# A change to a kernel

A Trainium2 kernel in raw Bass. Each change is traced through the code before it is run; then its result is given, and at the end why.

## The inputs

From the reference program:

~~~python
D_MODEL = 1024
BATCH = 1
SEQ = 128
DEPTH = 2
DEC_BATCH = 1
DEC_SEQ = 128
PAST_LEN = 128
GRID_W = 64
ROPE_BASE = 10000.0
HEAD_DIM = 64
A_HEADS = 6
A_KV_HEADS = 2
A_GROUP = A_HEADS // A_KV_HEADS
WINDOW = 128
WBLK = 128
B_HEADS = 4
NA_KH = 8
NA_KW = 16
C_HEADS = 6
C_Q_RANK = 256
C_KV_RANK = 128
C_NOPE = 64
C_ROPE = 32
C_V = 64
MIX_W = (A_HEADS + B_HEADS + C_HEADS) * HEAD_DIM
IN_WIDTHS = (A_HEADS * HEAD_DIM, A_KV_HEADS * HEAD_DIM, A_KV_HEADS * HEAD_DIM,
             B_HEADS * HEAD_DIM, B_HEADS * HEAD_DIM, B_HEADS * HEAD_DIM,
             C_Q_RANK, C_KV_RANK, C_ROPE)
IN_COLS = sum(IN_WIDTHS)
HEAD_SCALE = HEAD_DIM ** -0.5
C_SCALE = (C_NOPE + C_ROPE) ** -0.5
QBLK = 128
N_EXPERTS = 64
TOP_K = 6
MOE_GROUPS = 8
MOE_TOPK_GROUPS = 4
D_EXPERT = 256
D_SHARED = 256
ROUTED_SCALE = 2.5
MOE_BLK = 128
NEG = -1e30
EPS = 1e-6
kernel_name = "hybrid_dit_prefix_step"
~~~

The reference program's inputs, by name, type and shape:

~~~text
x_prompt: float32 [1, 128, 1024]
x_sample: float32 [1, 128, 1024]
cache_a_k: float32 [1, 2, 128, 2, 64]
cache_a_v: float32 [1, 2, 128, 2, 64]
cache_b_k: float32 [1, 2, 128, 4, 64]
cache_b_v: float32 [1, 2, 128, 4, 64]
cache_c_kv: float32 [1, 2, 128, 128]
cache_c_krope: float32 [1, 2, 128, 32]
c: float32 [1, 1024]
c_ctx: float32 [1024]
norm1_g: float32 [2, 1024]
norm2_g: float32 [2, 1024]
w_ada: float32 [2, 1024, 6144]
b_ada: float32 [2, 6144]
w_in: float32 [2, 1024, 1824]
a_sink: float32 [2, 6]
b_rpb: float32 [2, 4, 15, 31]
c_q_norm_g: float32 [2, 256]
c_w_uq: float32 [2, 256, 576]
c_kv_norm_g: float32 [2, 128]
c_w_ukv: float32 [2, 128, 768]
w_out: float32 [2, 1024, 1024]
router_w: float32 [2, 1024, 64]
router_bias: float32 [2, 64]
exp_w_gate: float32 [2, 64, 1024, 256]
exp_w_up: float32 [2, 64, 1024, 256]
exp_w_down: float32 [2, 64, 256, 1024]
sh_w_gate: float32 [2, 1024, 256]
sh_w_up: float32 [2, 1024, 256]
sh_w_down: float32 [2, 256, 1024]
final_norm_g: float32 [1024]
~~~

## The kernel

This version passes the check below. Parts that the changes do not touch are left out, as marked.

~~~python
from contextlib import ExitStack
import numpy as np
import concourse.bass as bass
from concourse import mybir
F32 = mybir.dt.float32
BF16 = mybir.dt.bfloat16
I32 = mybir.dt.int32
ALU = mybir.AluOpType
ACT = mybir.ActivationFunctionType
AX = mybir.AxisListType
P = 128
DEPTH, D, T = 2, 1024, 128
KD = D // P
NG = 2
HD, NH = 64, 16
A_H, A_KV, B_H, C_H = 6, 2, 4, 6
A_GROUP = A_H // A_KV
CQ, CKV, CR, CN = 256, 128, 32, 64
CD = CN + CR
WIDTHS = (A_H * HD, A_KV * HD, A_KV * HD, B_H * HD, B_H * HD, B_H * HD, CQ, CKV, CR)
OFF = [sum(WIDTHS[:i]) for i in range(len(WIDTHS) + 1)]
O_QA, O_KA, O_VA, O_QB, O_KB, O_VB, O_CQ, O_CKV, O_KR, IN_COLS = OFF
NZ = IN_COLS // 4
HEAD_SCALE = HD ** -0.5
C_SCALE = CD ** -0.5
GRID_W, NA_KH, NA_KW = 64, 8, 16
# ... lines 27 to 29 left out
E, TOP_K, GROUPS, TOP_G, DE = 64, 6, 8, 4, 256
# ... lines 31 to 50 left out
def chunk_loads():
    loads = []
    for i, (kind, u) in enumerate(ORDER):
        if i == LOOP:
            loads += [(part, -1, e) for part in PARTS for e in range(2)]
        loads += [(part, i, e) for part in PARTS for e in range(FEW[kind])]
    return loads
LOADS = chunk_loads()
LIGHT = min(u for kind, u in ORDER if kind == "Q")
# ... lines 60 to 65 stand in the diff
V_B, V_N1, V_N2, V_QG, V_C, V_F, V_ROWS = 0, 48, 56, 64, 66, 82, 90
C_ROT64, C_ROT32, C_MASK, C_ID, C_UP = 0, 64, 96, 224, 352
# ... lines 68 to 70 left out
    row, col = (t // GRID_W).astype(np.float32), (t % GRID_W).astype(np.float32)
    k = np.zeros((P, C_COLS), np.float32)
    for at, dim in ((C_ROT64, HD), (C_ROT32, CR)):
# ... lines 74 to 93 left out
    for kind, u in ORDER:
# ... lines 95 to 99 left out
def backbone(nc, I, consts, skew, rows, O):
    y_prompt, y_sample, new_ak, new_av, new_bk, new_bv, new_ckv, new_kr = O
    ctx = ExitStack()
    with ctx:
        def sb(name, shape, dt=F32):
            return ctx.enter_context(nc.sbuf_tensor(name, shape, dt))
        def carve(buf):
            at = [0]
            def view(shape, parts=P):
                n = int(np.prod(shape))
                v = buf[0:parts, at[0]:at[0] + n]
                at[0] += n
                assert at[0] <= buf.shape[1]
                if len(shape) == 1:
                    return v
                names = "abcd"[:len(shape)]
                return v.rearrange(f"p ({' '.join(names)}) -> p {' '.join(names)}", **dict(zip(names, shape)))
            return view
# ... lines 118 to 122 left out
        ht = sb("ht", [P, KD, NG * T])
        wide = sb("wide", [P, NG, D])
        z = sb("z", [P, NG, IN_COLS])
        h2 = z[:].rearrange("p t c -> p (t c)")[:, 0:NG * D].rearrange("p (t d) -> p t d", t=NG)
# ... lines 127 to 134 left out
        modl = sb("modl", [P, DEPTH, 48, NG])
# ... lines 136 to 140 left out
        shr = sb("shr", [P, NG * E])
        w_uq = sb("w_uq", [P, 2, C_H * CD])
        w_ukv = sb("w_ukv", [P, C_H * 2 * HD])
        w_router = sb("w_router", [P, KD, E])
        rbias = sb("rbias", [P, E])
        kvg = sb("kvg", [P, CKV])
        sink = sb("sink", [P, NH])
        nsink = sb("nsink", [P, NH])
        cache = sb("cache", [P, 2 * A_KV * HD + 2 * B_H * HD + CKV + CR])
# ... lines 150 to 164 stand in the diff
        cqt = lat([2, NG, T])
        ckvt = lat([KEYT, T])
        qc = lat([NG, C_H, CD])
        pt = carve(pt_buf)([2, 512])
        nmax = sb("nmax", [P, NH])
# ... lines 170 to 176 stand in the diff
        lg = route_view([NG, E])
        mask = route_view([NG, E])
        top8 = route_view([NG, GROUPS, 8])
        gsc = route_view([NG, GROUPS])
        g8 = route_view([NG, GROUPS])
# ... lines 182 to 219 left out
        x1g = kt_buf[:, 0:KD * NG * T].rearrange("p (c n) -> p c n", c=KD)
        row16, row1 = rdiag[0:16, 0, :], rdiag[0:1, 1, :]
        by_expert = ada_sb[0:E, 0:4 * T]
        beyond = rdiag[:].rearrange("p g n -> p (g n)")[0:E, 0:2 * T]
        ps = ctx.enter_context(nc.psum_tensor("ps", [P, 8, 512], F32))
        ident = tbl[:, C_ID:C_ID + P]
        xview = ps[:, 0:4, :].rearrange("p b (c n) -> p (b c) n", c=2)
        cache_ak, cache_av = cache[:, 0:128], cache[:, 128:256]
        cache_bk, cache_bv = cache[:, 256:512], cache[:, 512:768]
        cache_ckv, cache_kr = cache[:, 768:896], cache[:, 896:928]
# ... lines 230 to 232 left out
        ada_first = [1, 1 + len(ada_late[0])]
        ada_at = [[(2, 4, 5), (7, 8, 9)], [(4, 6, 8)]]
# ... lines 235 to 254 left out
        s_sp = sem("s_sp")
        s_set = sem("s_set")
# ... lines 257 to 264 stand in the diff
                 "tt", "sa", "y0", "y1", "ya", "yb", "added", "x2",
                 "htn", "fin", "fin_t", "fin_c", "cval")
        S = {n: sem("s_" + n) for n in names}
# ... lines 268 to 283 left out
        def landed(l, n):
            c = chunk_of(l, n)
            upto = [LOADS[j] for m in range(l) for j in range(len(LOADS)) if chunk_of(m, j) == c]
            upto += [LOADS[j] for j in range(n + 1) if chunk_of(l, j) == c]
# ... lines 288 to 297 stand in the diff
                return cache_av[:, o:o + HD] if key_tile == 2 else z[:, key_tile, O_VA + o:O_VA + o + HD]
            if h < A_H + B_H:
# ... lines 300 to 344 stand in the diff
            sp.dma_start(wide[:, 0, :], I["x_prompt"][0]).then_inc(s_x, 16)
            sp.dma_start(wide[:, 1, :], I["x_sample"][0]).then_inc(s_x, 16)
            for l in range(DEPTH):
                for lo, src in ((V_B, I["b_ada"][l].rearrange("(r p) -> r p", p=P)),
# ... lines 349 to 354 left out
                    sp.dma_start(vec_rows[lo:lo + src.shape[0], l, :], src).then_inc(s_vec, 16)
            done = 0
            for l in range(DEPTH):
                w_in, w_out = I["w_in"][l], I["w_out"][l]
                es = entries[l]
                for i, ent in enumerate(es):
                    q = slots[l][ent]
                    dst = ring[:, q, :]
# ... lines 363 to 448 left out
        def _(pool):
            def small_loads(l):
                for dst, src in ((w_uq[:], I["c_w_uq"][l].rearrange("(k p) n -> p k n", p=P)),
                                 (w_ukv[:], I["c_w_ukv"][l]),
# ... lines 453 to 459 stand in the diff
                                 (cache_bv, I["cache_b_v"][0, l].rearrange("t h d -> t (h d)")),
                                 (cache_ckv, I["cache_c_kv"][0, l]),
                                 (cache_kr, I["cache_c_krope"][0, l])):
                    pool.dma_start(dst, src).then_inc(s_small, 16)
            def bias_table(l):
                for h in range(B_H):
                    for r in range(3):
# ... lines 467 to 469 left out
                        src = I["b_rpb"][l, h, rr:rr + 1, :].to_broadcast([GRID_W, RPB_C])
                        pool.dma_start(out, src).then_inc(s_skew1, 16)
# ... lines 472 to 474 left out
            pool.memset(sink[:], NEG).then_inc(s_set, 1)
# ... lines 476 to 481 left out
            for l in range(DEPTH):
                pool.wait_ge(S["ms"], 2 * l + 1)
                pool.tensor_tensor(rs[:], ms[:], mhalf[:, 0:NG], ALU.pow).then_inc(S["rs"], 1)
                if l == 0:
                    pool.wait_ge(s_skew0, 16)
# ... lines 487 to 493 stand in the diff
                        src = bass.AP(skew.tensor, skew.offset + rr * BB + NA_KW - 1,
                                      [[BW, GRID_W], [3 * BB, B_H], [1, GRID_W]])
                        pool.dma_start(bias_b[r * GRID_W:(r + 1) * GRID_W, :, c * GRID_W:(c + 1) * GRID_W],
                                       src).then_inc(s_bias, 16)
                pool.wait_ge(S["stat_d"], l + 1)
                pool.tensor_tensor(rst[:], st[:], mhalf[:, 0:4], ALU.pow).then_inc(S["stat_r"], 1)
                pool.wait_ge(S["z_d"], 4 * l + 2)
# ... lines 501 to 504 left out
                pool.dma_start(new_kr[0, l], z[:, 0, O_KR:IN_COLS]).then_inc(s_out, 16)
                pool.wait_ge(S["lat_d"], l + 1)
                pool.dma_start(new_ckv[0, l], z[:, 0, O_CKV:O_KR]).then_inc(s_out, 16)
# ... lines 508 to 514 stand in the diff
                pool.wait_ge(s_shift, 16 * (l + 1))
                pool.wait_ge(s_out, 96 * (l + 1))
                for t in range(NG):
                    pool.wait_ge(S["h2_a"], 2 * l + t + 1)
                    pool.tensor_tensor(h2[:, t, :].rearrange("p (b c a) -> p c a b", b=KD, c=KD),
                                       wide[:, t, :].rearrange("p (c a b) -> p c a b", b=KD, c=KD),
                                       shift_rows.rearrange("p (c g a b) -> p g c a b", g=NG, b=KD, c=KD)[:, t],
                                       ALU.add).then_inc(S["h2"], 1)
# ... lines 523 to 533 left out
        def _(pe):
# ... lines 535 to 584 left out
            for l in range(DEPTH):
# ... lines 586 to 622 left out
                for i in range(KEYT):
                    src = cache_ckv if i == 2 else z[:, i, O_CKV:O_KR]
                    last = pe.transpose(ps[:, 1, i * T:(i + 1) * T], src, ident)
                last.then_inc(S["kcq_t"], 1)
                pe.wait_ge(S["z_d"], 4 * l + 4)
# ... lines 628 to 630 left out
                pe.wait_ge(S["kcq_c"], 2 * l + 2)
                half = C_H * CD // 2
                for t in range(NG):
                    for n in range(2):
                        for c in range(2):
# ... lines 636 to 673 stand in the diff
                    tiles = (0,) if t == 0 else (1, 2)
# ... lines 675 to 689 stand in the diff
                def weighted_values(n):
                    t, h0, nh = score_groups[n]
# ... lines 692 to 711 stand in the diff
                scores(1)
                for n in range(NSG):
                    if n == 5:
                        pe.wait_ge(S["row_c"], l + 1)
# ... lines 716 to 743 stand in the diff
                    for i, at in enumerate(ada_at[l]):
# ... lines 745 to 756 stand in the diff
                def norm2_of(k):
# ... lines 758 to 761 left out
                    pe.wait_ge(S["x1g"], KD * l + k + 1)
# ... lines 763 to 765 left out
                    if k == KD - 1:
                        last.then_inc(S["logit"], 1)
                for c in range(KD):
# ... lines 769 to 774 stand in the diff
                    last.then_inc(S["y_mm"], 1)
# ... lines 776 to 778 left out
                for t in range(NG):
# ... lines 780 to 782 left out
                    last.then_inc(S["h2_t"], 1)
# ... lines 784 to 966 left out
        def _(act):
            own = [0]
            def then(ins):
                own[0] += 1
                ins.then_inc(s_act, 1)
                act.wait_ge(s_act, own[0])
# ... lines 973 to 981 left out
            for l in range(DEPTH):
                mod = modl[:, l]
                squares(S["x2"] if l else S["xt_c"], 4 * (l - 1))
                if l == 0:
                    act.wait_ge(S["cols_c"], 1)
                    act.activation(ctanh[:].rearrange("p a b -> p (a b)"), colsl[:, 0, V_C:V_C + 2 * KD], ACT.Tanh,
                                   scale=0.5).then_inc(S["ctanh"], 1)
                act.wait_ge(S["hn"], 2 * l + 1)
                act.wait_ge(S["mod"], 2 * l + 1)
                for c in range(4, KD):
                    for g in range(NG):
                        last = act.activation(ht[:, c, g * T:(g + 1) * T], ht[:, c, g * T:(g + 1) * T], ACT.Identity,
                                              scale=gs1[:, c, g:g + 1], bias=mod[:, c, g:g + 1])
# ... lines 995 to 1002 left out
                for t in range(NG):
                    act.wait_ge(S["z_mm"] if t == 0 else S["win_mm"], l + 1 if t == 0 else NWIN * (l + 1))
                    act.activation(z[:, t, NZ:2 * NZ], ps[:, 4 * t + 1, 0:NZ], ACT.Copy).then_inc(S["z_a"], 1)
                act.wait_ge(S["lat_d"], l + 1)
                for t in range(NG):
                    act.activation(z[:, t, 3 * NZ:O_CQ], ps[:, 4 * t + 3, 0:O_CQ - 3 * NZ], ACT.Copy)
                    act.activation(z[:, t, O_KR:IN_COLS], ps[:, 4 * t + 3, O_KR - 3 * NZ:NZ], ACT.Copy)\
                        .then_inc(S["z_a"], 1)
# ... lines 1011 to 1020 stand in the diff
                    act.wait_ge(S["nmax"], NSG * l + n + 1)
                    if n >= 2:
                        act.wait_ge(S["p_t"], NSG * l + n - 1)
# ... lines 1024 to 1029 stand in the diff
                    if n >= 2:
                        act.wait_ge(S["pv"], NSG * l + n - 1)
# ... lines 1032 to 1054 stand in the diff
                    act.activation(wide[:, c // 4, o:o + 256], xt[:, c, :], ACT.Square).then_inc(S["sq"], 1)
                act.wait_ge(S["lg"], l + 1)
                act.activation(score[:].rearrange("p a b -> p (a b)"), lg[:].rearrange("p a b -> p (a b)"), ACT.Tanh,
                               scale=0.5).then_inc(S["rtanh"], 1)
                for t in range(NG):
                    act.wait_ge(S["h2_t"], 2 * l + t + 1)
                    act.activation(wide[:, t, :].rearrange("p (h n) -> p h n", h=2), ps[:, 2 + 2 * t:4 + 2 * t, :], ACT.Copy,
                                   scale=rs[:, t:t + 1]).then_inc(S["h2_a"], 1)
# ... lines 1063 to 1107 left out
        def _(dve):
            own = [0]
            def then(ins):
                own[0] += 1
                ins.then_inc(s_dve, 1)
                dve.wait_ge(s_dve, own[0])
# ... lines 1114 to 1155 left out
            def ada_add(n):
                al, third = ([ada_early] + ada_late[0] + ada_late[1])[n]
                dve.wait_ge(S["ada_t"], n + 1)
                lo = 16 * third
                dve.tensor_tensor(modl[:, al, lo:lo + 16, :].rearrange("p (q j) g -> p j q g", q=4),
                                  ps[:, 6, :].rearrange("p (j q r) -> p j q r", j=4, q=4)[:, :, :, 0:NG],
                                  colsl[:, al, V_B + lo:V_B + lo + 16].rearrange("p (q j) -> p j q", q=4).unsqueeze(3)
                                  .to_broadcast([P, 4, 4, NG]), ALU.add).then_inc(S["ada_add"], 1)
# ... lines 1164 to 1170 left out
            dve.wait_ge(S["ada_add"], 1)
            gains(0, gs1, 8, V_N1)
            done = xdone = 0
            for l in range(DEPTH):
# ... lines 1175 to 1179 left out
                norm(2 * l + 1, 5, gs1, 0, mod)
                dve.wait_ge(S["stat_a"], l + 1)
                dve.tensor_scalar(st[:, 0:2], st[:, 0:2], 1.0 / CQ, EPS, ALU.mult, ALU.add)
                dve.tensor_scalar(st[:, 2:4], st[:, 2:4], 1.0 / CKV, EPS, ALU.mult, ALU.add).then_inc(S["stat_d"], 1)
# ... lines 1184 to 1190 stand in the diff
                for t in range(NG):
                    dve.tensor_scalar(z[:, t, O_CQ:O_CKV], ps[:, 4 * t + 3, O_CQ - 3 * NZ:O_CKV - 3 * NZ],
                                      rst[:, t:t + 1], None, ALU.mult)
                    last = dve.scalar_tensor_tensor(z[:, t, O_CKV:O_KR],
# ... lines 1195 to 1205 left out
                dve.wait_ge(S["z_d"], 4 * l + 4)
                dve.wait_ge(S["z_a"], 4 * l + 4)
                def rotate(x, at, width, heads, signal=None):
                    cos = tbl[:, at:at + width].unsqueeze(1).to_broadcast([P, heads, width])
                    sin = tbl[:, at + width:at + 2 * width].unsqueeze(1).to_broadcast([P, heads, width])
                    tmp = [rtmp[:, i, 0:heads * width].rearrange("p (h w) -> p h w", h=heads) for i in range(4)]
                    dve.tensor_tensor(tmp[0], x[:, :, 0, :], cos, ALU.mult)
                    dve.tensor_tensor(tmp[1], x[:, :, 1, :], sin, ALU.mult)
                    dve.tensor_tensor(tmp[2], x[:, :, 1, :], cos, ALU.mult)
                    then(dve.tensor_tensor(tmp[3], x[:, :, 0, :], sin, ALU.mult))
                    dve.tensor_tensor(x[:, :, 0, :], tmp[0], tmp[1], ALU.subtract)
                    last = dve.tensor_tensor(x[:, :, 1, :], tmp[2], tmp[3], ALU.add)
                    if signal is None:
                        then(last)
# ... lines 1220 to 1226 stand in the diff
                                             .rearrange("p (t n) -> p t n", t=NG),
                                             cols[:, V_QG + c:V_QG + c + 1], None, ALU.mult)
# ... lines 1229 to 1285 stand in the diff
                    for i, at in enumerate(ada_at[l]):
                        if n == at[-1] + 1:
# ... lines 1288 to 1297 stand in the diff
                    for g in range(NG):
                        o = (c // 4) * 256 + g * T
# ... lines 1300 to 1302 left out
                    last.then_inc(S["x1"], 1)
                    dve.wait_ge(S["x1"], KD * l + c + 1)
# ... lines 1305 to 1307 left out
                    last.then_inc(S["x1g"], 1)
# ... lines 1309 to 1449 left out
                    dve.tensor_copy(xexp[:, E:E + XU], urow[0:1, XU:2 * XU]).then_inc(S["more"], 1)
# ... lines 1451 to 1526 left out
def kernel(**inputs):
# ... lines 1528 to 1537 left out
    skew = nc.dram_tensor("skew", (B_H, 3, BB), F32, kind="Internal").ap()
# ... lines 1539 to 1543 left out
~~~

## The check

Each version is built for the chip and then run in the instruction-level simulator with its race detector on. The run must end, and the outputs must be finite and agree with the reference within bounds. A version can fail by a data race, a semaphore race, a deadlock, NaN or inf, wrong values, a read of memory that it has not written, or a refusal by the build. The simulator fills memory that was never written with NaN and refuses most reads of bytes that still belong to an earlier tile.

## Change 1, to the kernel above

~~~diff
--- before.py
+++ after.py
@@ -60,6 +60,9 @@
 PLACE = list(range(LIGHT)) + list(range(LIGHT + 2, E)) + [LIGHT, LIGHT + 1]
 KEYT = 3
 KH = A_KV + B_H + C_H
+PAIRS = A_GROUP + B_H // 2
+QSLOTS, KSLOTS = PAIRS + C_H, 1 + B_H // 2 + C_H
+TURN = (0, 1, 2, 11, 3, 4, 5, 10, 6, 13, 7, 12, 8, 15, 9, 14)
 BW = GRID_W + 2 * (NA_KW - 1)
 BB = 6144
 RPB_R, RPB_C = 2 * NA_KH - 1, 2 * NA_KW - 1
@@ -150,15 +153,15 @@
         bias_b = sb("bias_b", [P, B_H, T])
         st = sb("st", [P, 4])
         rst = sb("rst", [P, 4])
-        kc_buf = sb("kc_buf", [P, KEYT * C_H * CD])
+        route_buf = sb("route_buf", [P, KEYT * C_H * CD])
         vc_buf = sb("vc_buf", [P, KEYT * C_H * HD])
         heads = sb("heads", [P, 2 * CHUNK])
-        qt_buf, pr_buf, pt_buf = heads[:, 0:2048], heads[:, 2048:3072], heads[:, 3072:4096]
+        qt_buf, pt_buf = heads[:, 0:QSLOTS * NG * T], heads[:, QSLOTS * NG * T:QSLOTS * NG * T + 1024]
         kt_buf = sb("kt_buf", [P, KEYT * KH * T])
-        kc = carve(kc_buf)([KEYT, C_H, CD])
         vc = carve(vc_buf)([KEYT, C_H, HD])
-        qt = carve(qt_buf)([NH, T])
-        kt = carve(kt_buf)([KEYT, KH, T])
+        qt = carve(qt_buf)([QSLOTS, NG, T])
+        kt = carve(kt_buf)([KEYT, KSLOTS, T])
+        pr_buf = kt_buf[:, KEYT * KSLOTS * T:]
         pr = carve(pr_buf)([2, 512])
         rtmp = carve(pr_buf)([4, 256])
         lat = carve(ht[:].rearrange("p a b -> p (a b)"))
@@ -170,7 +173,7 @@
         sums = sb("sums", [P, NH])
         esink = sb("esink", [P, NH])
         rden = sb("rden", [P, NH])
-        route_view, plan_view = carve(kc_buf), carve(vc_buf)
+        route_view, plan_view = carve(route_buf), carve(vc_buf)
         score = route_view([NG, E])
         selv = route_view([NG, E])
         repl = route_view([NG, E])
@@ -257,8 +260,8 @@
         s_dve, s_act, s_pool = sem("s_dve"), sem("s_act"), sem("s_pool")
         names = ("xt_t", "xt_c", "vec_t", "cols_c", "ctanh", "csilu", "ada_mm", "ada_c", "ada_t", "ada_add", "win_mm", "mod", "sq", "ssq", "ms", "zl_mm", "rs", "rdiag", "rs_mm",
                  "hn", "ht_d", "ht_a", "z_mm", "z_d", "z_a", "stat_d", "stat_a", "stat_r", "lat_d", "kcq_t",
-                 "kcq_c", "qkv_mm", "qkv_c", "rope", "qk_t", "qk_d", "qk_a", "s_mm", "nmax", "prob", "p_t", "pt_c",
-                 "pv", "esum", "esink", "o", "o_t", "ot_c", "y_mm", "x1", "x1g", "h2_t", "h2_a", "h2", "row_t", "row_c", "shr_mm", "shr", "logit", "lg", "rtanh",
+                 "kcq_c", "qkv_mm", "qc_c", "v_mm", "v_c", "kn_mm", "kn_c", "rope", "qk_t", "qk_d", "qk_a", "s_mm", "nmax", "prob", "norm", "p_t", "pt_c",
+                 "pv", "ot_d", "ot_a", "y_mm", "x1", "x1g", "h2_t", "h2_a", "h2", "row_t", "row_c", "shr_mm", "shr", "logit", "lg", "rtanh",
                  "mask", "pos_mm", "cnt_mm", "key", "key_mm", "ohr", "exp_t", "exp_c", "xid_mm", "unit_mm", "nb", "cum_mm", "inr",
                  "one_t", "oneh", "ext_mm", "plan", "more", "we", "units", "sh_mm",
                  "sh_th", "sh_a", "sh_t", "sht_c", "sel", "sw", "ga", "gb", "xga", "xgb", "gl", "gu", "th", "a",
@@ -288,10 +291,11 @@
             return 16 * sum(i >= 0 for part, i, e in upto)
         def ada_count(ent):
             return [e for es in entries for e in es if e[0] == "ada"].index(ent) + 1
-        score_groups = [(0, h, 4) for h in range(0, NH, 4)] + [(1, h, 2) for h in range(0, NH, 2)]
+        score_groups = [(0, i, 4) for i in range(0, NH, 4)] + [(1, i, 2) for i in range(0, NH, 2)]
         NSG = len(score_groups)
-        def key_head(h):
-            return h // A_GROUP if h < A_H else h - A_H + A_KV
+        def has_sink(n):
+            t, h0, nh = score_groups[n]
+            return any(h < A_H for h in TURN[h0:h0 + nh])
         def value_of(h, key_tile):
             if h < A_H:
                 o = HD * (h // A_GROUP)
@@ -300,45 +304,48 @@
                 o = HD * (h - A_H)
                 return cache_bv[:, o:o + HD] if key_tile == 2 else z[:, key_tile, O_VB + o:O_VB + o + HD]
             return vc[:, key_tile, h - A_H - B_H, :]
-        def query_of(h, t):
+        def place_of(h):
             if h < A_H:
-                return z[:, t, O_QA + h * HD:O_QA + (h + 1) * HD]
+                j, a = divmod(h, A_GROUP)
+                return slice(HD * j, HD * (j + 1)), a, 0
             if h < A_H + B_H:
-                o = O_QB + (h - A_H) * HD
-                return z[:, t, o:o + HD]
-            return qc[:, t, h - A_H - B_H, :]
-        def key_of(kh, key_tile):
-            if kh < A_KV:
-                return cache_ak[:, kh * HD:(kh + 1) * HD] if key_tile == 2 else \
-                    z[:, key_tile, O_KA + kh * HD:O_KA + (kh + 1) * HD]
-            if kh < A_KV + B_H:
-                o = (kh - A_KV) * HD
-                return cache_bk[:, o:o + HD] if key_tile == 2 else z[:, key_tile, O_KB + o:O_KB + o + HD]
-            return kc[:, key_tile, kh - A_KV - B_H, :]
-        def dim_of(h):
-            return HD if h < A_H + B_H else CD
-        q_sets = [[("q", t, h) for h in range(0, NH, 4)] for t in range(NG)]
-        k_sets = [("k", kt_, h) for kt_ in range(KEYT) for h in range(0, KH, 4)]
-        NKQ = len(k_sets) + 4
-        QK_T = NKQ + 4
-        QK_D0, QK_A0 = (NKQ + 1) // 2, NKQ // 2
-        QK_D, QK_A = QK_D0 + 2, QK_A0 + 2
-        Q1_BANK = (0, 1, 6, 0)
-        def copy_heads(eng, sets, n, bank, on_act):
-            kind, i, h0 = sets[n]
-            first_c = A_H + B_H if kind == "q" else A_KV + B_H
-            runs = [(a, b) for a, b in ((h0, min(h0 + 4, first_c)), (max(h0, first_c), h0 + 4)) if a < b]
-            for a, b in runs:
-                wide_head = a >= first_c
-                d = CD if wide_head else HD
-                src = ps[0:d, bank, (a - h0) * T:(b - h0) * T].rearrange("p (h n) -> p h n", n=T)
-                dst = qt[0:d, a:b, :] if kind == "q" else kt[0:d, i, a:b, :]
-                scale = 1.0 if kind == "k" else (C_SCALE if wide_head else HEAD_SCALE)
-                if on_act:
-                    last = eng.activation(dst, src, ACT.Copy, scale=scale)
-                else:
-                    last = eng.tensor_scalar(dst, src, scale, None, ALU.mult)
-            last.then_inc(S["qk_a" if on_act else "qk_d"], 1)
+                a, j = divmod(h - A_H, 2)
+                return slice(HD * j, HD * (j + 1)), A_GROUP + a, 1 + a
+            c = h - A_H - B_H
+            return slice(0, CD), PAIRS + c, 1 + B_H // 2 + c
+        def pair_of(a, t):
+            o = a * P if a < A_GROUP else O_QB + (a - A_GROUP) * P
+            return z[:, t, o:o + P]
+        def key_pair(s, i):
+            if s == 0:
+                return cache_ak if i == 2 else z[:, i, O_KA:O_KA + P]
+            o = (s - 1) * P
+            return cache_bk[:, o:o + P] if i == 2 else z[:, i, O_KB + o:O_KB + o + P]
+        head_sets = [("kr", 0)] + [("k", i) for i in range(KEYT)] + [("q", a) for a in range(0, PAIRS, 2)] + \
+            [("c", h) for h in range(0, C_H, 2)]
+        NHS = len(head_sets)
+        QK_D, QK_A = (NHS + 1) // 2, NHS // 2
+        def copy_set(eng, n, on_act):
+            kind, i = head_sets[n]
+            bank = (n + 2) % 6
+            scale = 1.0
+            if kind == "kr":
+                dst = kt[CN:CD, :, 1 + B_H // 2:, :]
+                src = ps[CN:CD, bank, 0:KEYT * T].rearrange("p (i n) -> p i n", i=KEYT).unsqueeze(2)\
+                    .to_broadcast([CR, KEYT, C_H, T])
+            elif kind == "k":
+                dst = kt[:, i, 0:1 + B_H // 2, :]
+                src = ps[:, bank, 0:3 * T].rearrange("p (s n) -> p s n", s=3)
+            else:
+                d, at = (P, i) if kind == "q" else (CD, PAIRS + i)
+                scale = HEAD_SCALE if kind == "q" else C_SCALE
+                m = min(2, PAIRS - i) if kind == "q" else 2
+                dst = qt[0:d, at:at + m, :, :]
+                src = ps[0:d, bank, 0:m * NG * T].rearrange("p (s t n) -> p s t n", s=m, t=NG)
+            if on_act:
+                eng.activation(dst, src, ACT.Copy, scale=scale).then_inc(S["qk_a"], 1)
+            else:
+                eng.tensor_scalar(dst, src, scale, None, ALU.mult).then_inc(S["qk_d"], 1)
         @block.sync
         def _(sp):
             sp.dma_start(tbl[:], consts).then_inc(s_const, 16)
@@ -453,7 +460,9 @@
                                  (w_router[:], I["router_w"][l].rearrange("(k p) n -> p k n", p=P)),
                                  (rbias[:], I["router_bias"][l:l + 1, :].to_broadcast([P, E])),
                                  (kvg[:], I["c_kv_norm_g"][l:l + 1, :].to_broadcast([P, CKV])),
-                                 (sink[:, 0:A_H], I["a_sink"][l:l + 1, :].to_broadcast([P, A_H])),
+                                 (sink[:, 0:8].rearrange("p (j a) -> p j a", j=2)[:, :, 0:A_GROUP],
+                                  I["a_sink"][l:l + 1, :].rearrange("o (j a) -> o j a", j=2)
+                                  .to_broadcast([P, 2, A_GROUP])),
                                  (cache_ak, I["cache_a_k"][0, l].rearrange("t h d -> t (h d)")),
                                  (cache_av, I["cache_a_v"][0, l].rearrange("t h d -> t (h d)")),
                                  (cache_bk, I["cache_b_k"][0, l].rearrange("t h d -> t (h d)")),
@@ -487,7 +496,7 @@
                     bias_table(0)
                 pool.wait_ge(s_skew1, 16 * 12 * (l + 1))
                 if l:
-                    pool.wait_ge(S["o"], 2 * l)
+                    pool.wait_ge(S["nmax"], NSG * l)
                 for r in range(ROWS):
                     for c in range(ROWS):
                         rr = c - r + ROWS - 1
@@ -508,7 +517,7 @@
                 pool.wait_ge(S["row_c"], l + 1)
                 pool.dma_start(rows[0:1, :].rearrange("o (r n) -> (o r) n", r=16), row16).then_inc(s_rows, 16)
                 pool.wait_ge(s_rows, 16 * (l + 1))
-                pool.wait_ge(S["s_mm"], NSG * (l + 1))
+                pool.wait_ge(S["p_t"], NSG * (l + 1))
                 pool.dma_start(shift_rows, rows[0:1, :].to_broadcast([P, NG * D])).then_inc(s_shift, 16)
                 pool.wait_ge(S["ms"], 2 * l + 2)
                 pool.tensor_tensor(rs[:], ms[:], mhalf[:, 0:NG], ALU.pow).then_inc(S["rs"], 1)
@@ -636,38 +645,54 @@
                             last = pe.matmul(ps[:, 2 + 2 * t + n, 0:half], cqt[:, c, t, :],
                                              w_uq[:, c, n * half:(n + 1) * half], start=(c == 0), stop=(c == 1))
                     last.then_inc(S["qkv_mm"], 1)
+                by_head = w_ukv[:].rearrange("p (h s d) -> p h s d", s=2, d=HD)
                 for i in range(KEYT):
-                    b = 2 * i
-                    if i:
-                        pe.wait_ge(S["qkv_c"], 5 * l + i)
-                    for n in range(2):
-                        last = pe.matmul(ps[:, b + n, 0:384], ckvt[:, i, :], w_ukv[:, n * 384:(n + 1) * 384],
-                                         start=True, stop=True)
-                    last.then_inc(S["qkv_mm"], 1)
+                    pe.matmul(ps[:, (0, 1, 6)[i], 0:C_H * HD].rearrange("p (h d) -> p h d", d=HD), ckvt[:, i, :],
+                              by_head[:, :, 1, :], start=True, stop=True).then_inc(S["v_mm"], 1)
+                for c in range(C_H):
+                    if c in (0, 2):
+                        pe.wait_ge(S["qc_c"], 2 * l + c // 2 + 1)
+                    if c >= 4:
+                        pe.wait_ge(S["v_c"], 3 * l + c - 3)
+                    pe.matmul(ps[0:CN, (c + 2) % 6, 0:KEYT * T], by_head[:, c, 0, :],
+                              ckvt[:].rearrange("p i n -> p (i n)"), start=True, stop=True).then_inc(S["kn_mm"], 1)
                 ada_part(l, ada_late[l][0], 2)
-                sets = k_sets + q_sets[0] + q_sets[1]
-                pe.wait_ge(S["rope"], l + 1)
-                pe.wait_ge(S["qkv_c"], 5 * l + 5)
                 def head_set(n):
-                    kind, i, h0 = sets[n]
-                    if n >= 6:
-                        if n % 2 == 0:
-                            pe.wait_ge(S["qk_d"], QK_D * l + (n - 6) // 2 + 1)
-                        else:
-                            pe.wait_ge(S["qk_a"], QK_A * l + (n - 6) // 2 + 1)
-                    for j in range(4):
-                        if kind == "q":
-                            src, d = query_of(h0 + j, i), dim_of(h0 + j)
-                        else:
-                            src = key_of(h0 + j, i)
-                            d = HD if h0 + j < A_KV + B_H else CD
-                        last = pe.transpose(ps[0:d, n % 6, j * T:(j + 1) * T], src, ident)
+                    kind, i = head_sets[n]
+                    bank = (n + 2) % 6
+                    if n < 6:
+                        pe.wait_ge(S["kn_c"], C_H * l + n + 1)
+                    elif n % 2 == 0:
+                        pe.wait_ge(S["qk_d"], QK_D * l + (n - 6) // 2 + 1)
+                    else:
+                        pe.wait_ge(S["qk_a"], QK_A * l + (n - 6) // 2 + 1)
+                    if kind == "kr":
+                        for i in range(KEYT):
+                            src = cache[:, 768 + CKV - CN:928] if i == 2 else z[:, i, O_KR - CN:IN_COLS]
+                            last = pe.transpose(ps[0:CD, bank, i * T:(i + 1) * T], src, ident)
+                    elif kind == "k":
+                        for s in range(1 + B_H // 2):
+                            last = pe.transpose(ps[:, bank, s * T:(s + 1) * T], key_pair(s, i), ident)
+                    elif kind == "q":
+                        for a in range(i, min(i + 2, PAIRS)):
+                            for t in range(NG):
+                                o = ((a - i) * NG + t) * T
+                                last = pe.transpose(ps[:, bank, o:o + T], pair_of(a, t), ident)
+                    else:
+                        for h in range(i, i + 2):
+                            for t in range(NG):
+                                o = ((h - i) * NG + t) * T
+                                last = pe.transpose(ps[0:CD, bank, o:o + T], qc[:, t, h, :], ident)
                     last.then_inc(S["qk_t"], 1)
-                for n in range(NKQ):
+                pe.wait_ge(S["rope"], 2 * l + 1)
+                for n in range(NHS):
+                    if head_sets[n] == ("c", 0):
+                        pe.wait_ge(S["rope"], 2 * l + 2)
                     head_set(n)
-                pe.wait_ge(S["qk_d"], QK_D * l + QK_D0)
-                pe.wait_ge(S["qk_a"], QK_A * l + QK_A0)
+                pe.wait_ge(S["v_c"], 3 * l + 3)
                 ada_turn(ada_first[l])
+                pe.wait_ge(S["qk_d"], QK_D * (l + 1))
+                pe.wait_ge(S["qk_a"], QK_A * (l + 1))
                 def scores(n):
                     t, h0, nh = score_groups[n]
                     b = n % 2
@@ -675,15 +700,13 @@
                     if n >= 2:
                         pe.wait_ge(S["prob"], NSG * l + n - 1)
                     for j in range(nh):
-                        h = h0 + j
-                        d = dim_of(h)
-                        for m, i in enumerate(tiles):
-                            o = (j * len(tiles) + m) * T
-                            last = pe.matmul(ps[:, b, o:o + T], qt[0:d, h, :], kt[0:d, i, key_head(h), :],
-                                             start=True, stop=True)
+                        at, q, k = place_of(TURN[h0 + j])
+                        w = len(tiles) * T
+                        last = pe.matmul(ps[:, b, j * w:(j + 1) * w].rearrange("p (i n) -> p i n", n=T), qt[at, q, t, :],
+                                         kt[at, tiles[0]:tiles[-1] + 1, k, :], start=True, stop=True)
                     last.then_inc(S["s_mm"], 1)
                 def probs_by_key(n):
-                    pe.wait_ge(S["prob"], NSG * l + n + 1)
+                    pe.wait_ge(S["norm"], NSG * l + n + 1)
                     for j in range(4):
                         last = pe.transpose(ps[:, 2 + n % 2, j * T:(j + 1) * T], pr[:, n % 2, j * T:(j + 1) * T], ident)
                     last.then_inc(S["p_t"], 1)
@@ -692,20 +715,22 @@
                     tiles = (0,) if t == 0 else (1, 2)
                     pe.wait_ge(S["pt_c"], NSG * l + n + 1)
                     if n == 4:
-                        pe.wait_ge(S["o"], 2 * l + 1)
-                    for j in range(nh):
-                        h = h0 + j
-                        for m, i in enumerate(tiles):
+                        pe.wait_ge(S["ot_d"], 2 * l + 1)
+                    if n == 5:
+                        pe.wait_ge(S["ot_a"], 2 * l + 1)
+                    for m, i in enumerate(tiles):
+                        for j in range(nh):
+                            h = TURN[h0 + j]
                             o = (j * len(tiles) + m) * T
-                            last = pe.matmul(ps[:, 4 + h // 8, (h % 8) * HD:(h % 8 + 1) * HD],
-                                             pt[:, n % 2, o:o + T], value_of(h, i),
+                            last = pe.matmul(ps[HD * (h % 2):HD * (h % 2 + 1), 4 + h // 8, h // 2 % 4 * T:(h // 2 % 4 + 1) * T],
+                                             value_of(h, i), pt[:, n % 2, o:o + T],
                                              start=(m == 0), stop=(m == len(tiles) - 1))
                     last.then_inc(S["pv"], 1)
                 def shift_row():
-                    pe.transpose(ps[0:16, 3, 0:P], modl[:, l, 24:24 + KD, :].rearrange("p c g -> p (c g)"), ident)
+                    pe.transpose(ps[0:16, 6, 0:P], modl[:, l, 24:24 + KD, :].rearrange("p c g -> p (c g)"), ident)
                     for g in range(NG):
                         for c in range(KD):
-                            last = pe.matmul(ps[0:1, 3, P + g * E:P + (g + 1) * E], modl[:, l, 24 + c, g:g + 1],
+                            last = pe.matmul(ps[0:1, 6, P + g * E:P + (g + 1) * E], modl[:, l, 24 + c, g:g + 1],
                                              w_router[:, c, :], start=(c == 0), stop=(c == KD - 1))
                     last.then_inc(S["row_t"], 1)
                 scores(0)
@@ -716,28 +741,13 @@
                         pe.matmul(ps[:, 6, 0:NG * E], ones[0:1, :], row1, start=True, stop=True)\
                             .then_inc(S["shr_mm"], 1)
                     probs_by_key(n)
-                    if n + 2 < 4:
+                    if n + 2 < NSG:
                         scores(n + 2)
-                    if n >= 1 and n != 4:
-                        weighted_values(n - 1)
                     if n == 3:
-                        weighted_values(3)
                         pe.wait_ge(S["ada_add"], ada_first[l] + 1)
                         shift_row()
-                        for m in range(4):
-                            kind, i, h0 = q_sets[1][m]
-                            if m == 3:
-                                pe.wait_ge(S["qk_d"], QK_D * l + QK_D0 + 1)
-                            for j in range(4):
-                                last = pe.transpose(ps[0:dim_of(h0 + j), Q1_BANK[m], j * T:(j + 1) * T],
-                                                    query_of(h0 + j, i), ident)
-                            last.then_inc(S["qk_t"], 1)
-                        pe.wait_ge(S["qk_d"], QK_D * (l + 1))
-                        pe.wait_ge(S["qk_a"], QK_A * (l + 1))
-                        scores(4)
-                        scores(5)
-                    if n >= 4 and n + 2 < NSG:
-                        scores(n + 2)
+                    if n >= 1:
+                        weighted_values(n - 1)
                     for i, at in enumerate(ada_at[l]):
                         if n == at[-1] + 2:
                             ada_turn(ada_first[l] + 1 + i)
@@ -745,12 +755,7 @@
                         if n in at:
                             ada_part(l, ada_late[l][1 + i], at.index(n))
                 weighted_values(NSG - 1)
-                for t in range(NG):
-                    pe.wait_ge(S["o"], 2 * l + t + 1)
-                    for c in range(KD):
-                        last = pe.transpose(xview[:, c, t * T:(t + 1) * T], wide[:, t, c * P:(c + 1) * P], ident)
-                last.then_inc(S["o_t"], 1)
-                pe.wait_ge(S["ot_c"], 2 * l + 2)
+                pe.wait_ge(S["ot_d"], 2 * l + 2)
                 pe.wait_ge(S["ada_add"], ada_first[l] + len(ada_late[l]))
                 for i in range(2):
                     pe.wait_ge(s_ring[slots[l][("out", i)]], ring_count(l, ("out", i)))
@@ -769,6 +774,8 @@
                     if c >= 4:
                         pe.wait_ge(S["x1"], KD * l + c - 3)
                     for k in range(KD):
+                        if (c, k) == (0, 4):
+                            pe.wait_ge(S["ot_a"], 2 * l + 2)
                         w = ring[:, slots[l][("out", k // 4)], (k % 4) * D + c * P:(k % 4) * D + (c + 1) * P]
                         last = pe.matmul(ps[:, 4 + c % 4, (c // 4) * 256:(c // 4) * 256 + 256], w, ht[:, k, :],
                                          start=(k == 0), stop=(k == KD - 1))
@@ -1011,10 +1018,14 @@
                 act.wait_ge(S["kcq_t"], 2 * l + 2)
                 act.activation(ckvt[:].rearrange("p a b -> p (a b)"), ps[:, 1, 0:KEYT * T], ACT.Copy)\
                     .then_inc(S["kcq_c"], 1)
-                sets = k_sets + q_sets[0] + q_sets[1]
-                for n in range(1, NKQ, 2):
-                    act.wait_ge(S["qk_t"], QK_T * l + n + 1)
-                    copy_heads(act, sets, n, n % 6, True)
+                for c in range(C_H):
+                    act.wait_ge(S["kn_mm"], C_H * l + c + 1)
+                    act.activation(kt[0:CN, :, 1 + B_H // 2 + c, :],
+                                   ps[0:CN, (c + 2) % 6, 0:KEYT * T].rearrange("p (i n) -> p i n", i=KEYT), ACT.Copy)\
+                        .then_inc(S["kn_c"], 1)
+                for n in range(1, NHS, 2):
+                    act.wait_ge(S["qk_t"], NHS * l + n + 1)
+                    copy_set(act, n, True)
                 def probs(n):
                     t, h0, nh = score_groups[n]
                     w = 512 // nh
@@ -1024,6 +1035,8 @@
                     for j in range(nh):
                         last = act.activation(pr[:, n % 2, j * w:(j + 1) * w], ps[:, n % 2, j * w:(j + 1) * w], ACT.Exp,
                                               bias=nmax[:, h0 + j:h0 + j + 1], accum_out=sums[:, h0 + j:h0 + j + 1])
+                    if has_sink(n):
+                        last = act.activation(esink[:, h0:h0 + nh], esink[:, h0:h0 + nh], ACT.Exp)
                     last.then_inc(S["prob"], 1)
                 def key_copy(n):
                     act.wait_ge(S["p_t"], NSG * l + n + 1)
@@ -1032,23 +1045,20 @@
                     act.activation(pt[:, n % 2, :], ps[:, 2 + n % 2, :], ACT.Copy).then_inc(S["pt_c"], 1)
                 for n in range(NSG):
                     if n == 4:
-                        key_copy(3)
-                        act.wait_ge(S["esum"], 2 * l + 1)
-                        act.activation(esink[:], esink[:], ACT.Exp).then_inc(S["esink"], 1)
                         act.wait_ge(S["row_t"], l + 1)
-                        act.activation(row16, ps[0:16, 3, 0:P], ACT.Copy)
-                        act.activation(row1, ps[0:1, 3, P:2 * P], ACT.Copy).then_inc(S["row_c"], 1)
-                        for m in range(1, 4, 2):
-                            act.wait_ge(S["qk_t"], QK_T * l + NKQ + m + 1)
-                            copy_heads(act, sets, NKQ + m, Q1_BANK[m], True)
+                        act.activation(row16, ps[0:16, 6, 0:P], ACT.Copy)
+                        act.activation(row1, ps[0:1, 6, P:2 * P], ACT.Copy).then_inc(S["row_c"], 1)
                     probs(n)
-                    if n >= 1 and n != 4:
+                    if n >= 1:
                         key_copy(n - 1)
+                    if n == 5:
+                        act.wait_ge(S["pv"], NSG * l + 4)
+                        act.activation(ht[:, 4:8, 0:T], ps[:, 5, :].rearrange("p (c n) -> p c n", n=T), ACT.Copy)\
+                            .then_inc(S["ot_a"], 1)
                 key_copy(NSG - 1)
-                act.wait_ge(S["esum"], 2 * l + 2)
-                act.activation(esink[:], esink[:], ACT.Exp).then_inc(S["esink"], 1)
-                act.wait_ge(S["o_t"], l + 1)
-                act.activation(ht[:, 4:8, :], xview[:, 4:8, :], ACT.Copy).then_inc(S["ot_c"], 1)
+                act.wait_ge(S["pv"], NSG * (l + 1))
+                act.activation(ht[:, 4:8, T:2 * T], ps[:, 5, :].rearrange("p (c n) -> p c n", n=T), ACT.Copy)\
+                    .then_inc(S["ot_a"], 1)
                 for c in range(KD):
                     act.wait_ge(S["x1"], KD * l + c + 1)
                     o = (c % 4) * 256
@@ -1184,7 +1194,11 @@
                 dve.wait_ge(s_small, 16 * 12 * (l + 1))
                 dve.tensor_scalar(nsink[:], sink[:], -1.0, None, ALU.mult)
                 def move_z(t, n):
-                    dve.tensor_copy(z[:, t, n * NZ:(n + 1) * NZ], ps[:, 4 * t + n, 0:NZ]).then_inc(S["z_d"], 1)
+                    if n == 0:
+                        dve.tensor_copy(z[:, t, 0:O_KA].rearrange("p (a j d) -> p a j d", j=A_KV, d=HD),
+                                        ps[:, 4 * t, 0:O_KA].rearrange("p (j a d) -> p a j d", j=A_KV, d=HD))
+                    lo = O_KA if n == 0 else n * NZ
+                    dve.tensor_copy(z[:, t, lo:(n + 1) * NZ], ps[:, 4 * t + n, lo - n * NZ:NZ]).then_inc(S["z_d"], 1)
                 dve.wait_ge(S["z_mm"], l + 1)
                 move_z(0, 0)
                 dve.wait_ge(S["stat_r"], l + 1)
@@ -1220,7 +1234,8 @@
                     else:
                         last.then_inc(signal, 1)
                 rotate(z[:, 1, 0:O_VA].rearrange("p (h s w) -> p h s w", s=2, w=32), C_ROT64, 32, A_H + A_KV)
-                rotate(z[:, 1, O_KR:IN_COLS].rearrange("p (h s w) -> p h s w", s=2, w=16), C_ROT32, 16, 1)
+                rotate(z[:, 1, O_KR:IN_COLS].rearrange("p (h s w) -> p h s w", s=2, w=16), C_ROT32, 16, 1,
+                       S["rope"])
                 dve.wait_ge(S["kcq_t"], 2 * l + 1)
                 for c in range(2):
                     last = dve.tensor_scalar(cqt[:, c, :, :], ps[:, 0, c * 256:(c + 1) * 256]
@@ -1229,57 +1244,58 @@
                 last.then_inc(S["kcq_c"], 1)
                 half = C_H * CD // 2
                 for t in range(NG):
-                    dve.wait_ge(S["qkv_mm"], 5 * l + t + 1)
+                    dve.wait_ge(S["qkv_mm"], 2 * l + t + 1)
                     dve.tensor_copy(qc[:, t, :, :].rearrange("p (a h) d -> p a (h d)", a=2),
-                                    ps[:, 2 + 2 * t:4 + 2 * t, 0:half]).then_inc(S["qkv_c"], 1)
+                                    ps[:, 2 + 2 * t:4 + 2 * t, 0:half]).then_inc(S["qc_c"], 1)
                 for i in range(KEYT):
-                    b = 2 * i
-                    dve.wait_ge(S["qkv_mm"], 5 * l + i + 3)
-                    for n in range(2):
-                        src = ps[:, b + n, 0:384].rearrange("p (h d) -> p h d", d=2 * HD)
-                        dve.tensor_copy(kc[:, i, 3 * n:3 * n + 3, 0:CN], src[:, :, 0:CN])
-                        dve.tensor_copy(vc[:, i, 3 * n:3 * n + 3, :], src[:, :, CN:])
-                    kr = cache_kr if i == 2 else z[:, i, O_KR:IN_COLS]
-                    dve.tensor_copy(kc[:, i, :, CN:CD], kr.unsqueeze(1).to_broadcast([P, C_H, CR]))\
-                        .then_inc(S["qkv_c"], 1)
-                dve.wait_ge(S["qkv_c"], 5 * l + 2)
+                    dve.wait_ge(S["v_mm"], 3 * l + i + 1)
+                    dve.tensor_copy(vc[:, i, :, :].rearrange("p h d -> p (h d)"), ps[:, (0, 1, 6)[i], 0:C_H * HD])\
+                        .then_inc(S["v_c"], 1)
+                dve.wait_ge(S["qc_c"], 2 * l + 2)
+                dve.wait_ge(S["rope"], 2 * l + 1)
                 rotate(qc[:, 1, :, CN:CD].rearrange("p h (s w) -> p h s w", s=2), C_ROT32, 16, C_H,
                        S["rope"])
                 ada_copy(ada_first[l])
-                sets = k_sets + q_sets[0] + q_sets[1]
-                for n in range(0, NKQ, 2):
-                    dve.wait_ge(S["qk_t"], QK_T * l + n + 1)
-                    copy_heads(dve, sets, n, n % 6, False)
+                for n in range(0, NHS, 2):
+                    dve.wait_ge(S["qk_t"], NHS * l + n + 1)
+                    copy_set(dve, n, False)
                 def maxima(n):
                     t, h0, nh = score_groups[n]
                     w = 512 // nh
                     dve.wait_ge(S["s_mm"], NSG * l + n + 1)
                     b = ps[:, n % 2, :].rearrange("p (h w) -> p h w", h=nh)
-                    if t == 1 and A_H <= h0 < A_H + B_H:
-                        then(dve.tensor_tensor(b[:, :, 0:T], b[:, :, 0:T], bias_b[:, h0 - A_H:h0 - A_H + nh, :], ALU.add))
-                    then(dve.tensor_reduce(nmax[:, h0:h0 + nh], b, AX.X, ALU.max, negate=True))
-                    dve.tensor_tensor(nmax[:, h0:h0 + nh], nmax[:, h0:h0 + nh], nsink[:, h0:h0 + nh], ALU.min)\
-                        .then_inc(S["nmax"], 1)
-                def finish(t):
-                    dve.wait_ge(S["prob"], NSG * l + (4 if t == 0 else NSG))
-                    dve.wait_ge(S["nmax"], NSG * l + (4 if t == 0 else NSG))
-                    dve.tensor_tensor(esink[:], sink[:], nmax[:], ALU.add).then_inc(S["esum"], 1)
-                    dve.wait_ge(S["esink"], 2 * l + t + 1)
-                    then(dve.tensor_tensor(sums[:], sums[:], esink[:], ALU.add))
-                    then(dve.reciprocal(rden[:], sums[:]))
-                    dve.wait_ge(S["pv"], NSG * l + (4 if t == 0 else NSG))
-                    dve.tensor_tensor(wide[:, t, :].rearrange("p (b h d) -> p b h d", b=2, d=HD),
-                                      ps[:, 4:6, :].rearrange("p b (h d) -> p b h d", d=HD),
-                                      rden[:].rearrange("p (b h) -> p b h", b=2).unsqueeze(3)
-                                      .to_broadcast([P, 2, 8, HD]), ALU.mult).then_inc(S["o"], 1)
+                    for j in range(nh):
+                        h = TURN[h0 + j]
+                        if t == 1 and A_H <= h < A_H + B_H:
+                            then(dve.tensor_tensor(b[:, j, 0:T], b[:, j, 0:T], bias_b[:, h - A_H, :], ALU.add))
+                    at = slice(h0, h0 + nh)
+                    if not has_sink(n):
+                        dve.tensor_reduce(nmax[:, at], b, AX.X, ALU.max, negate=True).then_inc(S["nmax"], 1)
+                        return
+                    then(dve.tensor_reduce(nmax[:, at], b, AX.X, ALU.max, negate=True))
+                    then(dve.tensor_tensor(nmax[:, at], nmax[:, at], nsink[:, at], ALU.min))
+                    dve.tensor_tensor(esink[:, at], sink[:, at], nmax[:, at], ALU.add).then_inc(S["nmax"], 1)
+                def normalise(n):
+                    t, h0, nh = score_groups[n]
+                    at = slice(h0, h0 + nh)
+                    dve.wait_ge(S["prob"], NSG * l + n + 1)
+                    if has_sink(n):
+                        then(dve.tensor_tensor(sums[:, at], sums[:, at], esink[:, at], ALU.add))
+                    then(dve.reciprocal(rden[:, at], sums[:, at]))
+                    p = pr[:, n % 2, :].rearrange("p (h w) -> p h w", h=nh)
+                    dve.tensor_tensor(p, p, rden[:, at].unsqueeze(2).to_broadcast([P, nh, 512 // nh]), ALU.mult)\
+                        .then_inc(S["norm"], 1)
+                def values_out(t):
+                    dve.wait_ge(S["pv"], NSG * l + (3 if t == 0 else 10))
+                    dve.tensor_copy(ht[:, 0:4, t * T:(t + 1) * T], ps[:, 4, :].rearrange("p (c n) -> p c n", n=T))\
+                        .then_inc(S["ot_d"], 1)
                 ada_add(ada_first[l])
                 for n in range(NSG):
+                    maxima(n)
+                    if n:
+                        normalise(n - 1)
                     if n == 4:
-                        finish(0)
-                        for m in range(0, 4, 2):
-                            dve.wait_ge(S["qk_t"], QK_T * l + NKQ + m + 1)
-                            copy_heads(dve, sets, NKQ + m, Q1_BANK[m], False)
-                    maxima(n)
+                        values_out(0)
                     if n == 5:
                         dve.wait_ge(S["shr_mm"], l + 1)
                         dve.tensor_copy(shr[:], ps[:, 6, 0:NG * E]).then_inc(S["shr"], 1)
@@ -1288,10 +1304,9 @@
                             ada_copy(ada_first[l] + 1 + i)
                         if n == at[-1] + 2:
                             ada_add(ada_first[l] + 1 + i)
-                finish(1)
+                normalise(NSG - 1)
+                values_out(1)
                 dve.wait_ge(S["ada_add"], ada_first[l] + len(ada_late[l]))
-                dve.wait_ge(S["o_t"], l + 1)
-                dve.tensor_copy(ht[:, 0:4, :], xview[:, 0:4, :]).then_inc(S["ot_c"], 1)
                 gains(l, gs2, 32, V_N2)
                 for c in range(KD):
                     dve.wait_ge(S["y_mm"], KD * l + c + 1)
~~~

### Trace

1. Hunks in order.
- Constants: PAIRS=5, QSLOTS=11, KSLOTS=9, and the TURN head order.
- Buffers: `kc` goes. `qt`/`pt` are recut in `heads`, `kt` becomes [3,9,128], and `pr`/`rtmp` move to the tail of `kt_buf`.
- `route_view` is renamed onto `route_buf`.
- Semaphores: qc_c, v_mm, v_c, kn_mm, kn_c, norm, ot_d and ot_a are added; qkv_c, esum, esink, o, o_t and ot_c are removed.
- Helpers: `place_of`, `pair_of`, `key_pair`, `head_sets`, `copy_set`.
- Pool: sink load layout, bias wait on nmax, shift wait on p_t.
- PE: v and kn matmuls, head sets, scores, transposed value products, and shift row in bank 6.
- ACT: kn copies, the esink exp inside `probs`, and the ot copies.
- DVE: `move_z` permutation, two rope signals, `maxima`, `normalise`, `values_out`.

2. Space. `qt` takes 11*256=2816 and `pt` 1024, so 3840 of the 4096 columns in `heads`. `kt` takes 3*9*128=3456 of 4608, leaving 1152 for the 1024 of `pr`. The largest `rtmp` row is 8 heads*32=256, which fits. Other users of these bytes in later phases are in lines left out.

3. Are sink columns matched to TURN? The load fills columns 0..2 and 4..6. TURN has heads 0,1,2 at 0..2 and 3,4,5 at 4..6. Columns 3 and 7 keep `pool.memset(sink[:], NEG)`. They match.

4. Layout of q. `move_z` writes heads as (a j d), so pair a holds heads a and a+3. `place_of` uses `divmod(h, A_GROUP)`, giving j as the half and a as the slot. For B, `divmod(h - A_H, 2)` agrees with contiguous pairs at O_QB. The key slots 0, 1+a and 3+c agree with `copy_set`. Consistent.

5. PSUM banks before the head sets. The v matmuls use banks 0,1,6. The kn matmuls c=0..5 use banks 2,3,4,5,0,1. c=0 waits for qc_c 2l+1 (banks 2,3), c=2 for 2l+2 (banks 4,5), c=4 for v_c 3l+1 (bank 0), and c=5 for 3l+2 (bank 1). Each bank has been read out by then. Bank 6 is protected from `ada_turn` by `pe.wait_ge(S["v_c"], 3 * l + 3)`.

6. Head sets. NHS=1+3+3+3=10, in banks 2,3,4,5,0,1,2,3,4,5. Set 0 waits for kn_c 6l+1, set 5 for 6l+6. Set 6 waits for qk_d 5l+1, set 9 for qk_a 5l+2. These are the copies of sets n-6. Set 7 is ("c",0) and waits for rope 2l+2, which the DVE gives before `ada_copy` and its copies. The DVE's `ada_copy` there needs the PE part issued before the head sets, so nothing blocks.

7. The kr set transposes 96 columns, `cache[:, 832:928]` or z from O_KR-64, so rows 64:96 are the rope part. `copy_set` reads and writes partitions 64:96 over [32,3,6,128]. This is legal for VectorE, and disjoint from ACT's rows 0:64.

8. Score matmuls now use row halves. Could disjoint row tiles meet in one bank? Group 2 is heads 6,13,7,12: rows 0:64, 0:96, 64:128, 0:96. A 96-row head stands between the halves and overlaps both. Groups 0 and 1 each keep their two-per-slot heads on one half, and the pairs at t=1 never hold two disjoint tiles. The Trainium skill's page "PSUM — Partial Sum Buffer" reports a collision for different row tiles in one bank and quadrant; the interposed head appears to keep them apart, though that page does not settle overlapping tiles.

9. Value products with m outside j open two accumulation groups at once. The same page says `first_mm` clears a bank by quadrant. The t=1 pairs are (0,1),(2,11),(3,4),(5,10),(6,13),(7,12),(8,15),(9,14). Every pair has one odd and one even head, so partitions 0:64 and 64:128, different quadrants. No partial sum is lost.

10. Output copies. Bank 4 holds heads 0..7, complete after groups 0..2 (pv 3) and, for t=1, after group 9 (pv 10). Bank 5 is read at pv 4 and 12. PE group 4 writes only bank 4 after ot_d; group 5 touches bank 5 after ot_a. `qc` in `ht` has been transposed before scores begin, so overwriting it is ordered.

11. Now the order of waits in the main loop. PE trip n starts with `probs_by_key(n)`, which waits `S["norm"], NSG * l + n + 1`. The DVE runs `normalise(n - 1)` in its trip n, so norm count n+1 comes only in DVE trip n+1. The loop has a one-trip lag that the old wait on prob did not have. Does any DVE wait in trip n need something the PE issues in trip n after that wait?

12. First trips, l=0. DVE trip 1 does maxima(1) and normalise(0), and PE trip 0 passes at norm 1. PE trip 2 waits for norm 3, from DVE trip 3, whose maxima(3) needs scores(3) from PE trip 1. Good.
DVE trip 4: maxima(4) needs scores(4) from PE trip 2; normalise(3) gives norm 4; values_out(0) needs pv 3 from PE trip 3, open by then. ACT trip 4 needs row_t, also from PE trip 3.
DVE trip 5 waits for shr_mm; the PE issues that matmul before `probs_by_key(5)`, so it passes.

13. DVE trip 6: `ada_at[0]` is [(2,4,5),(7,8,9)], so n == 5+1 runs `ada_copy(2)`. It needs the PE part of trip 5, which follows `probs_by_key(5)` at norm 6. normalise(5) has run earlier in DVE trip 6, so this passes.

14. DVE trip 7: maxima(7) has scores(7) from PE trip 5. normalise(6) brings norm to 7, so the PE leaves `probs_by_key(6)` and reaches trip 7. Then n == 5+2 runs `ada_add(ada_first[l] + 1 + i)` = ada_add(2), whose line is `dve.wait_ge(S["ada_t"], n + 1)`, that is ada_t >= 3. The third turn is `ada_turn(2)`, placed in PE trip 7 by `if n == at[-1] + 2`, after `probs_by_key(7)`. That call waits for norm >= 8, which only normalise(7) gives, in DVE trip 8. The DVE cannot leave trip 7 before ada_t 3.

15. Could ada_t reach 3 otherwise? The body of `ada_turn` is left out. Its printed calls before this point are the one with ada_first[0]=1 and the early one 0. The pre-loop `ada_add(1)` waits for 2, matching one increment per turn, so 3 needs turn 2. Nor can norm reach 8: norm has a single incrementing line, in `normalise`. The cycle is closed on every schedule. In layer 1 the same shape stands at trip 10, with `ada_at[1]` = (4,6,8).

16. Weighing. Layout, banks, accumulation quadrants and counts hold on the printed lines; overlapping row tiles remain the lesser doubt. The certain fault is the cycle in layer 0, trip 7: the DVE waits for ada_t from a PE instruction that stands behind a wait for norm 8, which the DVE gives one trip later. The forecast is a hang, met before any output can be compared.

Verdict before the run: it deadlocks (chance of passing: 4 in 100).

### Result

The version failed with a data race.

~~~text
PsumBankConflict: PSUM bank conflict (core 0): PE WRITE(ps) and the earlier PE WRITE(ps) both use PSUM bank 0, partitions 0-31, and nothing orders them: the earlier instruction is PE instruction #242 and engine PE is only synchronized with PE instructions through #237. PSUM collision: two Tensor Engine matmuls from different row tiles (stationary operands at SBUF partitions 0 and 64, tiling mode 64x128) write the same PSUM bank quadrant (partitions 0-127 and 0-127) without ordering. The PE array runs different row tiles of one tiling mode concurrently; on trn2 this is NRT error 1004 (PSUM_COLLISION) at 4 or more fp32 columns per matmul and silently wrong sums at 1-2 columns.
Prior Instruction I-3043 :  PE Matmult wait:S[s_prob]>=1 out=[dt.float32@ps_set:[[4096, 128], [1, 128]]] in=[dt.float32@kt_buf_set+128:[[4608, 64], [1, 128]], dt.float32@heads_set+768:[[4096, 64], [1, 128]]] start_tensor_calc=True stop_tensor_calc=True tile_size=(64, 128) tile_position=(0, 0) 
Current Instruction I-3045 :  PE Matmult out=[dt.float32@ps_set+256:[[4096, 128], [1, 128]]] in=[dt.float32@kt_buf_set+295040:[[4608, 64], [1, 128]], dt.float32@heads_set+262912:[[4096, 64], [1, 128]]] start_tensor_calc=True stop_tensor_calc=True tile_size=(64, 128) tile_position=(64, 0) 
~~~

## Trying a fix

The earlier write, I-3043, reads `kt_buf` offset 128 and `heads` offset 768: head 6, rows 0:64. I-3045 reads 295040 = 64*4608 + 128 and 262912 = 64*4096 + 768: head 7, rows 64:128, bank columns from 256. So `scores(2)` writes bank 0 from row tiles 0 and 64. For the checker, head 13 between them orders nothing, contrary to step 8. The `TURN` line set this off; group 3 repeats it with heads 8 and 9. A repair must give each group one 64-row half while its pairs keep mixed parity. Swapping (7,12) with (8,15) does both without a new semaphore. Bank 4 then completes at pv 4 and 11, so the first `values_out` moves to trip 5. Step 14's cycle stands behind this fault, so `ada_turn` moves before `probs_by_key(n)`.

~~~diff
--- before.py
+++ after.py
@@ -63,5 +63,5 @@
 PAIRS = A_GROUP + B_H // 2
 QSLOTS, KSLOTS = PAIRS + C_H, 1 + B_H // 2 + C_H
-TURN = (0, 1, 2, 11, 3, 4, 5, 10, 6, 13, 7, 12, 8, 15, 9, 14)
+TURN = (0, 1, 2, 11, 3, 4, 5, 10, 6, 13, 8, 15, 7, 12, 9, 14)
 BW = GRID_W + 2 * (NA_KW - 1)
 BB = 6144
@@ -741,4 +741,7 @@
                         pe.matmul(ps[:, 6, 0:NG * E], ones[0:1, :], row1, start=True, stop=True)\
                             .then_inc(S["shr_mm"], 1)
+                    for i, at in enumerate(ada_at[l]):
+                        if n == at[-1] + 2:
+                            ada_turn(ada_first[l] + 1 + i)
                     probs_by_key(n)
                     if n + 2 < NSG:
@@ -749,7 +752,4 @@
                     if n >= 1:
                         weighted_values(n - 1)
-                    for i, at in enumerate(ada_at[l]):
-                        if n == at[-1] + 2:
-                            ada_turn(ada_first[l] + 1 + i)
                     for i, at in enumerate(ada_at[l]):
                         if n in at:
@@ -1287,5 +1287,5 @@
                         .then_inc(S["norm"], 1)
                 def values_out(t):
-                    dve.wait_ge(S["pv"], NSG * l + (3 if t == 0 else 10))
+                    dve.wait_ge(S["pv"], NSG * l + (4 if t == 0 else 11))
                     dve.tensor_copy(ht[:, 0:4, t * T:(t + 1) * T], ps[:, 4, :].rearrange("p (c n) -> p c n", n=T))\
                         .then_inc(S["ot_d"], 1)
@@ -1295,5 +1295,5 @@
                     if n:
                         normalise(n - 1)
-                    if n == 4:
+                    if n == 5:
                         values_out(0)
                     if n == 5:
~~~

Groups 2 and 3 now hold heads 6, 8 and heads 7, 9, so no score bank meets both halves; reuse of a bank is ordered through `prob`. DVE trip 5 runs `normalise(4)` before waiting for pv 4, so PE trip 4 can supply it. `ada_turn` follows norm n, by when `ada_copy` has run, and precedes the wait for norm n+1. Left-out waits in `ada_turn` and left-out users of `kt_buf` remain the chief risk; a pass is likely. Chance of passing: 80 in 100.

The patched version passed the check.

The run confirms that the patched version passes; it was not run on a chip. It cures the race by separating the row halves, but the `ada_turn` move was not tested alone. "A repair must give each group one 64-row half" is too strong: a wait between the halves would also order them. Given up: the bank 4 copies now wait for pv 4 and 11 instead of 3 and 10. "No score bank meets both halves" holds only within a group: bank 0 takes heads 0 and 1 in group 4 and heads 3 and 4 in group 6, and the wait on `prob` orders the two.

## Why change 1 failed

The rule comes from the message and the Trainium skill's PSUM page: matmuls from different row tiles of one tiling mode may not write one bank and quadrant without synchronization, disjoint columns included. `scores` waits before its first matmul and increments after its last, so nothing orders the matmuls within a group.

Before the change every score matmul read `qt[0:d, h, :]` and `kt[0:d, i, key_head(h), :]`, so all of them started at partition 0 and no group could hold two disjoint row tiles. Between groups that share a bank, the wait on `prob` gave the order, and it still does.

The message and page give error 1004 at this width. No run here shows whether the 96-row matmul between the two would keep them apart on a chip, so harm there is unclear.

The trace in hindsight. Step 8 went wrong. It listed the rows of group 2 correctly, then closed on "the interposed head appears to keep them apart", which was only a guess. The page asks software to synchronize different row tiles, and the printed loop has no wait there. Step 8 also passed over group 3, heads 8 and 9.

Step 16 ranked this below the hang, although `scores(2)` is issued in PE trip 0, long before trip 7.

The cycle of steps 11 to 15 recounts correctly on the printed lines: `ada_add(2)` in DVE trip 7 wants ada_t 3, while the PE's turn stands behind norm 8. It is likely real but no run showed it, since the race came first. Step 15 counts the early turn 0 among the printed calls, but that call stands in lines left out, as does the body of `ada_turn`. The patched version does not have it: its turn stands before `probs_by_key(7)`, where the PE has needed only norm 7, and `normalise(6)` gives that before `ada_add(2)` in the same DVE trip.

To carry over. When operands are packed into partition halves, list the start partition and row count of every matmul that writes a PSUM bank between two waits. Different row tiles of one tiling mode that write the same bank and quadrant, such as 64 rows from 0 and 64 rows from 64, need a synchronization between them, and a wider matmul in between does not count as one for the checker.
